# A change to a kernel

A Trainium2 kernel in raw Bass. Each change is traced through the code before it is run; then its result is given, and at the end why.

## The inputs

From the reference program:

~~~python
D_MODEL = 1024
BATCH = 1
SEQ = 1024
DEPTH = 1
MIX_WIDTH = D_MODEL
PLE_DIM = 256
DA_WIDTH = MIX_WIDTH // 2
DA_HEADS = 4
DA_V_DIM = DA_WIDTH // DA_HEADS
DA_HEAD_DIM = DA_V_DIM // 2
ROT_DIM = DA_HEAD_DIM // 4
ROPE_THETA = 500000.0
Q_BLOCK = 128
HG_WIDTH = MIX_WIDTH - DA_WIDTH
HG_HEADS = 4
HG_KEY_DIM = HG_WIDTH // HG_HEADS
HG_VAL_DIM = HG_WIDTH // HG_HEADS
CHUNK = 64
D_FF = 2816
CONV_WIDTH = 3
EPS = 1e-6
IN_SPLIT_SIZES = (
    DA_HEADS * 2 * DA_HEAD_DIM,
    DA_HEADS * 2 * DA_HEAD_DIM,
    DA_HEADS * DA_V_DIM,
    HG_HEADS * HG_KEY_DIM,
    HG_HEADS * HG_KEY_DIM,
    HG_HEADS * HG_KEY_DIM,
    HG_HEADS * HG_VAL_DIM,
    HG_HEADS * HG_VAL_DIM,
)
IN_COLS = sum(IN_SPLIT_SIZES)
IN_SPLIT_POINTS = tuple(int(c) for c in np.cumsum(IN_SPLIT_SIZES)[:-1])
HEAD_DIM = 64
CONV_HEADS = 4
ATTN_HEADS = 8
SGU_HEADS = 4
CONV_W = CONV_HEADS * HEAD_DIM
ATTN_W = ATTN_HEADS * HEAD_DIM
SGU_W = SGU_HEADS * HEAD_DIM
D_MIX = CONV_W + ATTN_W + SGU_W
def setup_inputs(seed=0):
    out = dict(first_inputs(seed))
    for name, value in second_inputs(seed + 1).items():
        if name != "x":
            out[name + "_2"] = value
    return out
def setup_inputs(seed=0):
    import zlib
    import numpy as np
    out = dict(_drawn_inputs(seed))
    spreads = {}
    factors = {'lam_q1': 64.0,
     'hg_lb_gamma': 3.104,
     'ffn_conv_b': 5.149,
     'norm_ple_g': 6.537,
     'q_norm_g_2': 5.144,
     'k_norm_g_2': 7.132,
     'sgu_norm_g_2': 6.376,
     'sgu_b_2': 4.696,
     'norm3_g_2': 36.358}
    for name, (base, spread) in spreads.items():
        noise = np.random.default_rng([zlib.crc32(name.encode()), seed]).standard_normal(out[name].shape)
        drawn = base * np.exp(spread * noise) if base else spread * noise
        out[name] = jnp.asarray(drawn.astype(out[name].dtype))
    for name, factor in factors.items():
        out[name] = (out[name] * factor).astype(out[name].dtype)
    return out
~~~

## The kernel

This version passes the check below. Parts that the changes do not touch are left out, as marked.

~~~python
import itertools
from contextlib import ExitStack
import numpy as np
import concourse.bass as bass
from concourse import mybir
F32 = mybir.dt.float32
F32R = mybir.dt.float32r
I32 = mybir.dt.int32
ALU = mybir.AluOpType
ACT = mybir.ActivationFunctionType
AX_X = mybir.AxisListType.X
P = 128
T = 1024
HALF = 512
KT = 8
# ... lines 16 to 54 left out
U_SU = U_CV1 + 3
U_OUT2 = U_SU + 2
U_PLE2 = U_OUT2 + KT
# ... lines 58 to 76 left out
E_A22, E_S1, E_S3, E_A11, E_S2, E_A12, E_S4 = range(7)
B_OF = ("T4", "T1", "T3", "B11", "T2", "B21", "B22")
BANK = (0, 1, 2, 3, 4, 3, 4)
BANK_FIRST = (0, 4, 1, 6, 5, 6, 5)
PRE = 5
COMB = {"T4": 0, "T1": 1, "T3": 2, "T2": 3}
# ... lines 83 to 89 stand in the diff
        self.entry0, self.full0, self.pair0, self.group0 = entry0, full0, pair0, group0
        self.n_pairs = groups * pairs
        self.first_due, self.second_due = DUE[turn]
        self.full = 7 * self.n_pairs + 2 * KT * groups
        self.kinds = []
# ... lines 95 to 103 left out
        self.index = {kind: n for n, kind in enumerate(self.kinds)}
        self.slot = [(order if n < switch else late_order)[n % 4] for n in range(self.entries)]
        self.before = [max([m for m in range(n) if self.slot[m] == self.slot[n]], default=None)
                       for n in range(self.entries)]
    def begins(self, q):
        return q % self.pairs == 0 and q > 0
    def place(self, e):
        return self.slot[e - self.entry0]
    def downs_before(self, q, i):
        g = q // self.pairs
        return g if q % self.pairs or i >= PRE else max(g - 1, 0)
    def entry(self, q, i):
        return self.entry0 + self.index["pair", q, i]
    def down_entry(self, g, c):
        return self.entry0 + self.index["down", g, c]
# ... lines 119 to 125 stand in the diff
    def emb_done(self, v, h):
        return 2 * KT * self.turn + KT * v + 4 * h + 4
    def emb_loads(self, v):
        return self.pair0 + self.n_pairs + 2 * self.turn + v + 1
def first_loads(ff, q, g=None, c=None):
    before = 0 if ff is FF1 else FF1.n_pairs + 2 * FF1.groups
# ... lines 132 to 136 left out
DUE = ((E_S3, E_A11), (E_A22, E_S1))
# ... lines 138 to 142 left out
def half_no(u, hf):
    return 2 * u + hf + 1
# ... lines 145 to 147 left out
def filling(u0, n, slots, nk=KT, first=0, end=None):
    steps = [(u, hf, k) for u in range(u0, u0 + n) for hf in range(2) for k in range(nk)][first:end]
# ... lines 150 to 187 left out
def bass_two_blocks(nc, io):
    ctx = ExitStack()
    with ctx:
# ... lines 191 to 206 left out
        TMP = 188 * KB
# ... lines 208 to 210 left out
        ss = at("ss", T, TMP + 8256 + 4096)
# ... lines 212 to 297 left out
        p_raw = [at(f"p_raw{k}", T, S0 + o * KB) for k, o in enumerate((32, 56))]
        e_hi = at("e_hi", (PT, T), S0 + 40 * KB, F32R)
        e_lo_ = [at(f"e_lo_{k}", T, S0 + o * KB, F32R) for k, o in enumerate((32, 56))]
# ... lines 301 to 305 left out
        class Operands:
            def __init__(self, name, places, hidden, squares):
                self.comb = [[at(f"{name}_comb{n}{j}", (4, HALF), pl[n] * KB, F32R) for n in range(2)]
                             for j, pl in enumerate(places)]
                self.stage = [at(f"{name}_stage{j}", (4, HALF), pl[1] * KB) for j, pl in enumerate(places)]
                self.lower = [[at(f"{name}_lower{n}{j}", T, pl[2 + n] * KB, F32R) for n in range(2)]
                              for j, pl in enumerate(places)]
                self.first = [[at(f"{name}_first{n}{j}", HALF, pl[4 + n] * KB, F32R) for n in range(2)]
                              for j, pl in enumerate(places)]
# ... lines 315 to 317 left out
            def block(self, name, j, low):
                if name == "B11":
                    return self.first[j][low][:, :]
                if name in ("B21", "B22"):
                    c = HALF * (name == "B22")
# ... lines 323 to 331 stand in the diff
        asum = at("asum", HALF, TMP + 8256)
        pad = at("pad", 1032, TMP)
        uv = at("uv", (2, HALF), TMP + 4128)
        uv_row = uv[:, :, :].rearrange("p a b -> p (a b)")
        conv = at("conv", T, TMP + 8256 + 4096)
# ... lines 337 to 350 left out
        acc_free = sem("acc_free")
# ... lines 352 to 357 left out
        ss_ready = sem("ss_ready")
# ... lines 359 to 441 left out
        t_stage = sem("t_stage")
        t_hi = sem("t_hi")
        t_lo = sem("t_lo")
# ... lines 445 to 473 left out
        def _(sp_):
# ... lines 475 to 498 left out
            def swap_rows(h, i):
                t = 1 - i
                sp_.wait_ge(acc_free, half_no(U_DA + 3 * h + i, 1))
# ... lines 502 to 538 left out
            def weights(name, u0, n, cols=(T, T), first=0, skip=0):
                src = io[name]
# ... lines 541 to 585 left out
            def load_chunk(ff, name, g, c):
# ... lines 587 to 596 left out
                src = io[name][g, :, c * HALF:(c + 1) * HALF]
# ... lines 598 to 768 left out
        def _(pe):
            mm = nc.tensor.matmul
            def k_step(u, hf, k, s, hi, lo, nk, bank=None, free=None):
# ... lines 772 to 776 left out
                elif k == 0 and bank == hf and not (isinstance(u, int) and half_no(u, hf) <= 2):
                    pe.wait_ge(acc_free, half_no(u, hf) - 2)
# ... lines 779 to 786 left out
            def gemm_half(u, hf, s, hi, lo, nk, wait_k=None, first=0, end=None):
# ... lines 788 to 794 left out
            def fill_out(slot):
                for u, hf, k in slot:
# ... lines 797 to 801 left out
                    if k == 0:
                        if hf == 0:
                            pe.wait_ge(w_split, u + 1)
                        pe.wait_ge(acc_free, half_no(u, hf) - (4 if 0 < j < 7 else 2))
# ... lines 806 to 813 left out
            def gated_half(u, hf, k):
                if k == 0 and hf == 0:
                    pe.wait_ge(w_split, u + 1)
                if k == 0:
                    pe.wait_ge(acc_free, half_no(u, hf) - (4 if u > U_OUTH else 2))
# ... lines 819 to 826 left out
            def gemm(u, s, hi, lo, nk, wait_k=None):
                gemm_half(u, 0, s, hi, lo, nk, wait_k)
                gemm_half(u, 1, s, hi, lo, nk)
            def gemm_loop(u0, n, hi, lo, nk, wait_k=None, first=0):
                with pe.Fori(first, n // 2, 1) as i:
                    for s in range(2):
                        gemm(u0 + 2 * i + s, s, hi, lo, nk, wait_k if s == 0 else None)
# ... lines 834 to 850 left out
            def row_sums(src, first=0, more=False):
                for half, ones in enumerate((lower_rows, upper_rows)):
                    for r in range(4):
                        c = 2 * r + half
                        last = mm(ps[32 * r:32 * r + 32, 7, first:first + P], ones, src[:, c * P:(c + 1) * P],
                                  start=half == 0, stop=half == 1 and not more, skip_group_check=True)
                if more:
                    for r in range(4):
                        last = mm(ps[32 * r:32 * r + 32, 7, first:first + P], guard[:, 32 * r:32 * r + 32],
                                  ident[:, :], start=False, stop=True, skip_group_check=True)
                last.then_inc(st_sum, 1)
# ... lines 862 to 878 left out
            def product_step(ff, of, q, i, j, bank, start, stop, done):
                r = ff.place(ff.entry(q, i))
                w = slice(j * P, (j + 1) * P)
                wh, wl = ring(w_hi, r)[:, w], ring(w_lo, r)[:, w]
                hi, lo = of.block(B_OF[i], j, 0), of.block(B_OF[i], j, 1)
                mm(ps[:, bank, :], wh, hi, start=start, stop=False, skip_group_check=True)
                mm(ps[:, bank, :], wh, lo, start=False, stop=False, skip_group_check=True)
                last = mm(ps[:, bank, :], wl, hi, start=False, stop=stop, skip_group_check=True)
                if done:
                    last.then_inc(f_full, 1)
# ... lines 889 to 903 left out
            def downward(ff, of, g):
                for c in range(4):
                    r = ff.place(ff.down_entry(g, c))
                    pe.wait_ge(e_lo, ff.down_entry(g, c) + 1)
                    for t in range(2):
                        for hf in range(2):
# ... lines 910 to 914 left out
                            for k in range(NB):
# ... lines 916 to 919 left out
                                hi, lo = of.hidden[0][k][:, cols], of.hidden[1][k][:, cols]
                                mm(ps[:, bank, :], wh, hi, start=(k == 0), stop=False)
                                mm(ps[:, bank, :], wh, lo, start=False, stop=False)
                                last = mm(ps[:, bank, :], wl, hi, start=False, stop=(k == NB - 1))
                            last.then_inc(f_full, 1)
            def embed(ff, v):
                n = ff.pair0 + ff.n_pairs - 1
                for h in range(2):
                    r = ff.place(ff.emb_entry(v, h))
                    pe.wait_ge(e_lo, ff.emb_entry(v, h) + 1)
                    for t in range(2):
                        for hf in range(2):
# ... lines 932 to 946 left out
                            for k in range(PT):
                                if e == 0:
                                    pe.wait_ge(p_lo, 2 * ff.turn + k + 1)
                                last = mm(out, ring(w_hi, r)[:, w[k]], e_lo_[k][:, c], start=False,
# ... lines 951 to 958 stand in the diff
                            if i in (0, 2):
# ... lines 960 to 979 stand in the diff
                downward(ff, of, ff.groups - 1)
                embed(ff, 1)
            for k in range(KT + 2):
                if k < KT:
# ... lines 984 to 989 left out
                if k == KT:
                    pe.wait_ge(param_in, 32)
                    pe.wait_ge(ss_ready, KT)
                    row_sums(ss)
# ... lines 994 to 1034 left out
            def values_turned(h):
                pe.wait_ge(acc_free, half_no(U_DA + 3 * h + 2, 1))
# ... lines 1037 to 1041 left out
            for t in (1, 0):
                pe.wait_ge(acc_free, half_no(U_DA + 1 - t, 1))
# ... lines 1044 to 1083 left out
            for h in range(HEADS):
# ... lines 1085 to 1095 left out
                pe.wait_ge(acc_free, half_no(u + 3, 1))
# ... lines 1097 to 1139 left out
                if h + 1 == HEADS:
                    pe.wait_ge(acc_free, half_no(U_OUT + 5, 1))
# ... lines 1142 to 1338 left out
        def _(dve):
            tt = nc.vector.tensor_tensor
            ts = nc.vector.tensor_scalar
            stt = nc.vector.scalar_tensor_tensor
            steps = [0]
            def step(ins):
                ins.then_inc(dve_step, 1)
                steps[0] += 1
                dve.wait_ge(dve_step, steps[0])
            def col(name, j=0, n=1):
                return vec[:, bass.ds(VEC[name] + j, n)]
# ... lines 1350 to 1484 left out
            def low(h, t, m):
                dve.wait_ge(qk_high, 4 * h + 2 * (1 - t) + m + 1)
                r, o = slice(64 * m, 64 * m + 64), slice(64 * (1 - m), 64 * (1 - m) + 64)
                hi = (dkk if t else dqs)[h % 2][m][r, :].bitcast(F32)
# ... lines 1489 to 1553 left out
            def mix_low(k, lo, hi):
                dve.wait_ge(f_hi, F_MIX + k + 1)
                tt(lo[:, :], mix[:, k, :], hi[:, :].bitcast(F32), ALU.subtract).then_inc(f_lo, 1)
            def add_part(slot):
                for u, hf in finished(slot, HEADS):
                    k, c = u - U_OUT, slice(hf * HALF, (hf + 1) * HALF)
                    dve.wait_ge(acc_full, half_no(u, hf))
                    dve.wait_ge(x_in[k], 32)
                    tt(xpart[k][:, c], ps[:, out_bank(k, hf), :], xpart[k][:, c], ALU.add).then_inc(acc_free, 1)
            def weights_low(u):
                dve.wait_ge(w_hi_done, u + 1)
                tt(w_lo[:, u % 2, :], w_raw[:, u % 2, :], w_hi[:, u % 2, :].bitcast(F32),
                   ALU.subtract).then_inc(w_split, 1)
            for h in range(HEADS):
# ... lines 1568 to 1578 left out
                def decay_pairs(l):
                    src, first = decays(l)
# ... lines 1581 to 1626 left out
                def decay(l, g):
                    hs, n = 1 << l, HALF >> (l + 1)
                    src, first = decays(l)
# ... lines 1630 to 1665 left out
                for d in range(2):
# ... lines 1667 to 1671 left out
                    for a, c in zip(order[:-1], order[1:]):
# ... lines 1673 to 1676 left out
                        else:
                            ins = stt(dst, hk[:, d, a * P:(a + 1) * P],
# ... lines 1679 to 1695 left out
            def rest(k):
                dve.wait_ge(f_hi, F_MIX2 + k + 1)
                tt(b_lo[:, k, :], mix[:, k, :], b_hi[:, k, :].bitcast(F32), ALU.subtract).then_inc(f_lo, 1)
            def add_to_x(u, k, old=None, bank=0):
                for hf in range(2):
                    c = slice(hf * HALF, (hf + 1) * HALF)
                    dve.wait_ge(acc_full, half_no(u, hf))
                    tt(x[:, k, c], ps[:, bank + hf, :], x[:, k, c] if old is None else old[:, c],
                       ALU.add).then_inc(acc_free, 1)
            def staged(of, jj, gain):
                k, k4 = jj, jj + KPAIR
                gk, g4 = col(gain, k), col(gain, k4)
                a, b = x[:, k, :], x[:, k4, :]
                t1, t2, t3, t4 = (of.stage[jj][:, COMB[t], :] for t in ("T1", "T2", "T3", "T4"))
                step(ts(t3, a[:, HALF:T], gk, None, ALU.mult))
                step(stt(t1, a[:, 0:HALF], gk, t3, ALU.mult, ALU.subtract))
# ... lines 1712 to 1720 stand in the diff
                if jj < 2:
                    lower_low(of, which, jj, gain)
                dve.wait_ge(t_hi, t0 + 3)
                tt(of.comb[jj][1][:, :, :], of.stage[jj][:, :, :], of.comb[jj][0][:, :, :].bitcast(F32),
# ... lines 1725 to 1731 stand in the diff
                for n in range(first, end):
                    dve.wait_ge(sq_ready, q + n + 1)
                    if n:
                        dve.wait_ge(ss_ready, q + n)
                    else:
                        dve.wait_ge(ss_zero, 1)
                    tt(ss[:, :], ss[:, :], late_sq[turn][n % 2][:, :], ALU.add).then_inc(ss_ready, 1)
            def out_projection(u0, turn, of, gain):
                def scaled(k):
                    dve.wait_ge(x_in[k], 16 * turn)
                    step(stt(x[:, k, :], x[:, k, :], col("final", k), rstd[:, :], ALU.mult, ALU.mult))
                nc.vector.memset(ss[:, :], 0.0).then_inc(ss_zero, 1)
                dve.wait_ge(xf_ready, 2)
                scaled(KORD[0])
                for n in range(KT):
# ... lines 1747 to 1749 left out
                    elif n == 5:
                        scaled(KORD[6])
                        scaled(KORD[7])
                    dve.wait_ge(acc_free, half_no(u0 + n, 1))
                    if n in (2, 4):
                        lows(of, 1, n // 2 - 1, gain)
                    elif n in (1, 3):
                        staged(of, n // 2, gain)
                    elif n == 5:
# ... lines 1759 to 1766 stand in the diff
            def add_down(ff, g, n):
                u, hf = n // 2, n % 2
                c = slice(hf * HALF, (hf + 1) * HALF)
                dve.wait_ge(f_full, ff.down_done(g, n))
                tt(x[:, u, c], ps[:, 5 + (2 * KT * (ff.group0 + g) + n) % 3, :], x[:, u, c],
                   ALU.add).then_inc(x_add, 1)
            def last_down(ff, h, gain):
                g = ff.groups - 1
                def low(k):
                    dve.wait_ge(h_hi, h + k + 1)
                    stt(a_lo[:, k, :], x[:, k, :], col(gain, k), a_hi[:, k, :].bitcast(F32), ALU.mult,
                        ALU.subtract).then_inc(h_lo, 1)
                dve.wait_ge(hid_lo, NB * (ff.group0 + g) + NB)
                nc.vector.memset(ss[:, :], 0.0).then_inc(ss_zero, 1)
# ... lines 1781 to 1788 left out
            def lower_row(ff, q, first, second, between=(lambda n: None)):
                n = 7 * (ff.pair0 + q)
                bk = BANK if q else BANK_FIRST
# ... lines 1792 to 1798 left out
                tt(first, ps[:, bk[E_A22], :], second, ALU.add).then_inc(f_read, 1)
                between(1)
                tt(second, second, ps[:, bk[E_S1], :], ALU.subtract).then_inc(f_read, 1)
                tt(uv[:, 1, :], uv[:, 0, :], ps[:, bk[E_S1], :], ALU.subtract).then_inc(f_read, 1)
                between(2)
                dve.wait_ge(f_read, n + 5)
            def hidden_low(of, n, k, src):
                dve.wait_ge(hid_hi, n + 1)
                tt(of.hidden[1][k][:, :], src, of.hidden[0][k][:, :].bitcast(F32), ALU.subtract).then_inc(hid_lo, 1)
# ... lines 1808 to 1811 left out
                        add_down(ff, q // ff.pairs - 1, j)
                return some
            nc.vector.memset(ss[:, :], 0.0).then_inc(ss_zero, 1)
            for n in range(KT):
                k = KORD[n]
# ... lines 1817 to 1827 stand in the diff
            for at_ in (0, T + 1):
                step(nc.vector.memset(pad[:, at_:at_ + 1], 0.0))
            def gated_tile(q):
                n = 7 * q
                bk = BANK if q else BANK_FIRST
# ... lines 1833 to 1850 left out
                step(ts(conv[:, :], pad[:, 0:T], col("conv_w0", q), col("conv_b", q), ALU.mult, ALU.add))
                some(2)
                step(stt(conv[:, :], gate, col("conv_w1", q), conv[:, :], ALU.mult, ALU.add))
                some(2)
                stt(conv[:, :], pad[:, 2:T + 2], col("conv_w2", q), conv[:, :], ALU.mult,
# ... lines 1856 to 1867 left out
            def final_low(k):
                dve.wait_ge(h_hi, H_1 + k + 1)
                stt(a_lo[:, k, :], x[:, k, :], dcol("fin_n1", k), a_hi[:, k, :].bitcast(F32), ALU.mult,
                    ALU.subtract).then_inc(h_lo, 1)
            def add_squares(k):
                dve.wait_ge(sq_ready, Q_1 + k + 1)
                tt(fss[:, :, :], fss[:, :, :], (fsq, fsq2)[k == KT - 2][:, :, :], ALU.add).then_inc(ss_ready, 1)
                dve.wait_ge(ss_ready, Q_1 + k + 1)
            def embedding(u0, turn, rs):
# ... lines 1877 to 1879 left out
                dve.wait_ge(ss_ready, Q_PLE + KT if turn == 0 else Q_3 + KT)
# ... lines 1881 to 1908 left out
            ts(fin, ps[:, 7, 0:P], 1.0 / T, EPS, ALU.mult, ALU.add).then_inc(st_var, 1)
# ... lines 1910 to 1914 left out
            ts(both, both, EPS, None, ALU.add).then_inc(st_var, 1)
# ... lines 1916 to 1972 left out
            def short_conv(j):
                dve.wait_ge(acc_free, half_no((U_CV1 if j else U_CV) + 2, 1))
# ... lines 1975 to 2048 left out
        def _(act):
            def av(out, in_, f, **kw):
                return nc.scalar.activation(out, in_, f, **kw)
            steps = [0]
            def step(ins):
                ins.then_inc(act_step, 1)
                steps[0] += 1
                act.wait_ge(act_step, steps[0])
# ... lines 2057 to 2059 left out
            def col(name, j=0, n=1):
                return vec[:, VEC[name] + j:VEC[name] + j + n]
# ... lines 2062 to 2099 left out
            for k in range(2):
                first_high(k)
                act.wait_ge(w_in[k], 16)
                av(w_hi[:, k, :], w_raw[:, k, :], ACT.Copy).then_inc(w_hi_done, 1)
# ... lines 2104 to 2122 left out
            def turned(h, qt, r):
# ... lines 2124 to 2127 left out
                av(dwt[:, r, :], ps[:, 6, :], ACT.Copy).then_inc(wt_ready, 1)
                if r == 1 and qt == 3:
                    output_half(h, 0)
            def output_half(h, hf):
                act.wait_ge(o_mm, KT * h + 4 * hf + 4)
                av(mix[:, h, hf * HALF:(hf + 1) * HALF], ps[:, 7, :], ACT.Copy).then_inc(o_out, 1)
            def high_q(h, m):
                act.wait_ge(qk_ready, 2 * h + 2)
                r = slice(64 * m, 64 * m + 64)
                av(dqs[h % 2][m][r, :], dq[h % 2][r, 0, :], ACT.Copy).then_inc(qk_high, 1)
            def high_k(h, m):
# ... lines 2139 to 2141 left out
                av(dkk[h % 2][m][r, :], dq[h % 2][r, 1, :], ACT.Copy).then_inc(qk_high, 1)
            def value_rows(h):
# ... lines 2144 to 2146 left out
                av(dvt[:, :, :], banks(4).rearrange("p (c e) -> p c e", c=KT), ACT.Copy).then_inc(v_ready, 1)
# ... lines 2148 to 2152 left out
            for m in range(2):
                r = slice(64 * m, 64 * m + 64)
                av(dqz[m][r, :], dq[0][r, 0, :], ACT.Copy).then_inc(z_in, 16)
# ... lines 2156 to 2180 left out
            def mix_high(k, hi):
                act.wait_ge(mix_ready, max(k + 1, HEADS))
                av(hi[:, :], mix[:, k, :], ACT.Copy).then_inc(f_hi, 1)
            def weights_high(u):
                act.wait_ge(w_in[u % 2], 16 * (u // 2 + 1))
                act.wait_ge(acc_full, half_no(u - 2, 1))
                av(w_hi[:, u % 2, :], w_raw[:, u % 2, :], ACT.Copy).then_inc(w_hi_done, 1)
            for h in range(HEADS):
                u = U_HG + 5 * h
                hzh = hz[h % 2]
                for d in range(2):
                    act.wait_ge(acc_free, half_no(u + 1 + d, 1))
                    av(hf_[:, d, :], hzh[d][:, :], ACT.Sigmoid).then_inc(sig_done, 1)
                    av(hk[:, d, :], hzh[d][:, :], ACT.Sigmoid, scale=-1.0).then_inc(sig_done, 1)
# ... lines 2195 to 2199 left out
                av(hvt[:, :, :], banks(2).rearrange("p (c e) -> p c e", c=KT), ACT.Copy).then_inc(v_ready, 1)
                if h + 1 < HEADS:
                    weights_high(u + 5)
                for l in range(LEVELS):
                    for g in range(2):
# ... lines 2205 to 2209 left out
                        av(hkd_flat[:, g * HALF:(g + 1) * HALF].rearrange("p (n h t) -> p n h t", h=2, t=hs),
                           halves(hk, l, g * HALF, HALF), ACT.Copy).then_inc(k_joined, 1)
# ... lines 2212 to 2216 left out
                for d in range(2):
# ... lines 2218 to 2220 left out
                    av(hkd[:, :, :], banks(2).rearrange("p (c e) -> p c e", c=KT),
                       ACT.Copy).then_inc(kdt_ready, 1)
# ... lines 2223 to 2229 left out
                act.wait_ge(acc_free, half_no(u + 4, 1))
                av(hg[:, :], hg[:, :], ACT.Silu).then_inc(silu_done, 1)
                act.wait_ge(ho_mm, h + 1)
                av(mix[:, HEADS + h, :], banks(6), ACT.Copy).then_inc(ho_out, 1)
# ... lines 2234 to 2236 left out
            def rounded(first, last, m):
                act.wait_ge(mix_ready, m)
                for k in range(first, last):
                    av(b_hi[:, k, :], mix[:, k, :], ACT.Copy).then_inc(f_hi, 1)
# ... lines 2241 to 2244 left out
            def prep_due(ff, q, gain, k):
                act.wait_ge(x_add, 2 * KT * (ff.group0 + ff.groups - 1) + 2 * k + 2)
                av(a_hi[:, k, :], x[:, k, :], ACT.Copy, scale=col(gain, k)).then_inc(h_hi, 1)
# ... lines 2248 to 2250 left out
                act.wait_ge(ss_ready, q + k - 1)
                av(sq[:, k % 2, 0:T], x[:, k, :], ACT.Square).then_inc(sq_ready, 1)
            def square_of(q, n, u):
                act.wait_ge(acc_free, half_no(u, 1))
                if n >= 2:
                    act.wait_ge(ss_ready, q + n - 1)
                av(sq[:, n % 2, 0:T], x[:, KORD[n], :], ACT.Square).then_inc(sq_ready, 1)
            def late_square(turn, n):
                q = (Q_FFN, Q_2)[turn]
                if n >= SQ_POOL[turn] + 2:
                    act.wait_ge(ss_ready, q + n - 1)
                av(late_sq[turn][n % 2][:, :], x[:, KORD[n], :], ACT.Square).then_inc(sq_ready, 1)
            def highs(of, jj, gain):
                av(of.first[jj][0][:, :], x[:, jj, 0:HALF], ACT.Copy, scale=col(gain, jj)).then_inc(t_hi, 1)
                av(of.lower[jj][0][:, :], x[:, jj + KPAIR, :], ACT.Copy, scale=col(gain, jj + KPAIR)).then_inc(t_hi, 1)
            def output_weights_high(u, cols):
                act.wait_ge(w_split, u)
# ... lines 2268 to 2275 stand in the diff
                av(e_hi[:, k, :], p_raw[k][:, :], ACT.Copy).then_inc(p_hi, 1)
            def leave_embedding(turn, e):
                k, hf = e // 2, e % 2
                act.wait_ge(e_mm, 2 * KT * turn + e + 1)
                av(emb[k][:, hf * HALF:(hf + 1) * HALF], ps[:, 2 * (e // KT) + e % 3, :], ACT.Copy).then_inc(e_out, 1)
            def entry_high(ff, e):
# ... lines 2282 to 2285 left out
                if before is not None:
# ... lines 2287 to 2289 left out
                    elif held == "down":
# ... lines 2291 to 2294 left out
                if kind == "emb":
                    act.wait_ge(quarter_in[2 + i], 16 * ff.emb_loads(q))
                    src = quarter[2 + i]
                elif kind == "down" and i % 2:
                    act.wait_ge(quarter_in[0], 16 * first_loads(ff, None, q, i))
                    src = quarter[0]
                elif kind == "down":
                    act.wait_ge(chunk_in, 16 * (2 * (ff.group0 + q) + i // 2 + 1))
                    src = chunk[:, :]
                elif i == E_A11:
                    act.wait_ge(quarter_in[0], 16 * first_loads(ff, q))
                    src = quarter[0]
                elif i == E_A12:
                    act.wait_ge(quarter_in[1], 16 * (n + 1))
                    src = quarter[1]
                elif i == E_A22:
                    act.wait_ge(quarter_in[3], 16 * (n + 2 * ff.turn + 1))
                    src = quarter[3]
                elif i == E_S3:
                    act.wait_ge(s_ready, 4 * n + 2)
                    src = quarter[2]
                else:
                    act.wait_ge(s_ready, 4 * n + {E_S1: 1, E_S2: 3, E_S4: 4}[i])
                    src = asum[:, :]
                av(ring(w_hi, ff.place(e)), src, ACT.Copy).then_inc(e_hi_done, 1)
            def copy_first(ff, q):
                act.wait_ge(f_full, ff.done(q, E_A11))
                if q == 0:
                    act.wait_ge(ss_ready, (Q_2 if ff.turn else Q_FFN) + SQ_POOL[ff.turn])
                elif ff.turn:
# ... lines 2325 to 2327 left out
                bk = BANK if q else BANK_FIRST
                av(uv[:, 0, :], ps[:, bk[E_A11], :], ACT.Copy).then_inc(p1_out, 1)
# ... lines 2330 to 2332 left out
            def gated_high(q):
                act.wait_ge(hid_ready, q + 1)
                av(of1.hidden[0][q % NB][:, :], conv[:, :], ACT.Copy).then_inc(hid_hi, 1)
            def squared_high(q, k):
                n = FF1.n_pairs + NB * q + k
                src = uv_row if k else pad[:, 0:T]
                act.wait_ge(hid_ready, n + 1)
                av(src, src, ACT.Square).then_inc(hid_sq, 1)
                act.wait_ge(hid_sq, NB * q + k + 1)
                av(of2.hidden[0][k][:, :], src, ACT.Copy).then_inc(hid_hi, 1)
            def feed_forward(ff, first_part, second_part, n_stat):
                for q in range(ff.n_pairs):
                    for i in range(7):
# ... lines 2346 to 2352 stand in the diff
                        if q and i == ff.second_due:
                            second_part(q - 1)
                        if i == (E_S2 if q else E_S1):
                            copy_first(ff, q)
                        if q + 1 == ff.n_pairs and i in (E_S2, E_A12):
# ... lines 2358 to 2364 left out
            def last_down(ff, q, gain, u0):
                e = ff.down_entry(ff.groups - 1, 0)
                for k in range(KT):
                    if k in (1, 3):
                        entry_high(ff, e + 4 + k // 2)
                    prep_due(ff, q, gain, k)
# ... lines 2371 to 2373 left out
                av(w_hi[:, 0, :], w_raw[:, 0, :], ACT.Copy).then_inc(w_hi_done, 1)
# ... lines 2375 to 2378 left out
                av(w_hi[:, 1, :], w_raw[:, 1, :], ACT.Copy).then_inc(w_hi_done, 1)
# ... lines 2380 to 2383 left out
            for n in range(KT):
                if n + 2 < KT:
                    output_weights_high(U_OUTH + n + 2, HALF)
                elif n == KT - 2:
                    entry_high(FF1, 1)
                else:
# ... lines 2390 to 2402 stand in the diff
            n_last = FF1.n_pairs - 1
            leave_embedding(0, 0)
            leave_embedding(0, 1)
            gelu(n_last)
            leave_embedding(0, 2)
# ... lines 2408 to 2415 left out
            def final_high(k):
                if k < KT - 1:
                    act.wait_ge(a_free, k + 1)
                av(a_hi[:, k, :], x[:, k, :], ACT.Copy, scale=dcol("fin_n1", k)).then_inc(h_hi, 1)
            def embedding(u0, turn, n):
                row_sqrt(n)
                keep_rstd(n)
                for k in range(KT):
                    for hf in range(2):
                        c = slice(hf * HALF, (hf + 1) * HALF)
                        act.wait_ge(acc_free, half_no(u0 + k, hf))
# ... lines 2427 to 2435 left out
                    else:
                        if k == KT - 1:
                            final_high(KT - 1)
                            act.wait_ge(ss_ready, Q_1 + KT - 2)
                        to = fsq2 if k == KT - 2 else fsq
                        av(to[:, 0, :], x[:, k, :], ACT.Square)
                        av(to[:, 1, :], x[:, k, :], ACT.Square, scale=col("final", k)).then_inc(sq_ready, 1)
# ... lines 2443 to 2452 left out
            def betas(p, n, hh, rest):
# ... lines 2454 to 2457 left out
                if rest:
                    if s >= 2:
                        act.wait_ge(scanned, 2 * (s - 2) + hh + 1)
                    av(sb[:, 2 * (s % 2) + hh, 0:w], z, ACT.Sigmoid, scale=-1.0).then_inc(sb_done, 1)
# ... lines 2462 to 2466 left out
            def turned_weights(p, n, hh):
# ... lines 2468 to 2472 left out
                av(swt[:, 2 * (s % 2) + hh, 0:w], ps[:, 6, 0:w], ACT.Copy).then_inc(swt_ready, 1)
            def out_rows(p, n):
                j, _, _, masked = SEGS[n]
                if j % 4 == 3 and (j < 4 or not masked):
                    act.wait_ge(so_mm, 2 * (NSEG * p + n) + 2)
                    c = slice(j // 4 * HALF, (j // 4 + 1) * HALF)
                    av(mix[:, 2 + p, c], ps[:, 7, :], ACT.Copy).then_inc(so_out, 1)
            def square(p, t):
                act.wait_ge(acc_free, half_no(U_SB + 3 * p + t, 1))
                act.wait_ge(st_sum, N_QK + p)
                av((c_buf, ss)[t][:, :], sk[p % 2][:, t, :], ACT.Square).then_inc(sq_qk, 1)
            for p in range(HEADS):
                if p == 0:
# ... lines 2486 to 2488 left out
                    av(rstd_f[:, :], banks(2), ACT.Copy).then_inc(xf_ready, 1)
                head_sqrt(N_QK + p)
                act.wait_ge(x_out, 16 * KT)
                for n in range(NSEG + 2):
# ... lines 2493 to 2495 left out
                    if n == 0:
                        act.wait_ge(sv_tr, p + 1)
                        av(svt[:, :, :], banks(6).rearrange("p (c e) -> p c e", c=KT),
                           ACT.Copy).then_inc(sv_ready, 1)
# ... lines 2500 to 2516 left out
            for j in range(2):
                act.wait_ge(acc_free, half_no(U_SV + j, 1))
# ... lines 2519 to 2521 left out
                av((c_buf, ss)[j][:, :], gv[:, j, :], ACT.Square).then_inc(g_sq, 1)
            head_sqrt(N_SG)
            for j in range(2):
                act.wait_ge(g_tr, j + 1)
                av(gvt[:, j, :, :], banks(6 - 4 * j).rearrange("p (c e) -> p c e", c=KT),
                   ACT.Copy).then_inc(gt_ready, 1)
            for j in range(2):
                act.wait_ge(acc_free, half_no(U_SU + j, 1))
                av(gu[:, j, :], gu[:, j, :], ACT.Gelu).then_inc(gelu_done, 1)
                output_weights_high(U_OUT2 + j, T)
# ... lines 2532 to 2534 left out
                else:
                    act.wait_ge(xf_ready, 1)
                    av(rstd[:, :], rstd_f[:, :], ACT.Copy).then_inc(xf_ready, 1)
                    rounded(7, 8, 2 * HEADS + 4)
            load_x(x_back)
            for n in range(KT - 2):
                output_weights_high(U_OUT2 + n + 2, T)
                square_of(Q_2, n, U_OUT2 + n)
                if n in (1, 3):
                    highs(of2, n // 2, "norm2")
                elif n in (2, 4):
                    combined_high(of2, 1, n // 2 - 1)
            act.wait_ge(b_free, 1)
            entry_high(FF2, FF2.entry0)
            entry_high(FF2, FF2.entry0 + 1)
            highs(of2, 2, "norm2")
            combined_high(of2, 1, 2)
# ... lines 2552 to 2560 stand in the diff
            feed_forward(FF2, lambda q: squared_high(q, 0), lambda q: squared_high(q, 1), N_2)
            squared_high(n_last, 0)
            leave_embedding(1, 0)
            leave_embedding(1, 1)
# ... lines 2565 to 2600 left out
def kernel(**inputs):
# ... lines 2602 to 2662 left out
    io = {k: nc.dram_tensor(f"in_{k}", a.shape, mybir.dt.from_np(a.dtype), kind="ExternalInput").ap()
          for k, a in arrays.items()}
    io["out"] = nc.dram_tensor("out_x", (P, KT, T), F32, kind="ExternalOutput").ap()
# ... lines 2666 to 2669 left out
~~~

## The check

Each version is built for the chip and then run in the instruction-level simulator with its race detector on. The run must end, and the outputs must be finite and agree with the reference within bounds. A version can fail by a data race, a semaphore race, a deadlock, NaN or inf, wrong values, a read of memory that it has not written, or a refusal by the build. The simulator fills memory that was never written with NaN and refuses most reads of bytes that still belong to an earlier tile.

## Change 1, to the kernel above

~~~diff
--- before.py
+++ after.py
@@ -83,7 +83,14 @@
 KORD = (0, 4, 1, 5, 2, 6, 3, 7)
 KPAIR = KT // 2
 SQ_POOL = (0, 6)
-T_USED = (3, 6, 8, 10)
+T_USED = (3, 6, 8)
+LAST_J = ((3, 9), (1, 10), (2, 11), (0, 12))
+FIRST_DONE = (3, 1, 2, 0, 4, 5, 6)
+T_LO = 14
+def t_highs(which, jj):
+    return (3 * KPAIR + 2) * which + 3 * jj
+def t_stages(which, jj):
+    return (KPAIR + 2) * which + jj
 class Plan:
     def __init__(self, turn, groups, pairs, entry0, full0, pair0, group0, order, late_order, switch):
         self.turn, self.groups, self.pairs = turn, groups, pairs
@@ -119,7 +126,8 @@
     def emb_entry(self, v, h):
         return self.entry0 + self.index["emb", v, h]
     def done(self, q, i):
-        return self.full0 + 7 * q + i + 1 + 2 * KT * self.downs_before(q, i)
+        place = i if q else FIRST_DONE.index(i)
+        return self.full0 + 7 * q + place + 1 + 2 * KT * self.downs_before(q, i)
     def down_done(self, g, n):
         pairs = 7 * self.pairs * (g + 1) + (PRE if g + 1 < self.groups else 0)
         return self.full0 + pairs + 2 * KT * g + n + 1
@@ -323,9 +331,9 @@
                     return self.lower[j][low][:, c:c + HALF]
                 return self.comb[j][low][:, COMB[name], :]
         of1 = Operands("fa", ((0, 8, 32, 36, 40, 42), (120, 24, 64, 44, 84, 86), (48, 104, 16, 92, 20, 22),
-                              (56, 96, 76, 68, 72, 74)), ((88, 80), (112, 116)), (112, 116))
+                              (56, -15, 76, 68, -7, -5)), ((88, 80), (112, 116)), (112, 116))
         of2 = Operands("fb", ((0, 8, 16, 20, 24, 26), (28, 36, 44, 48, 52, 54), (56, 96, 72, 76, 64, 66),
-                              (104, 120, 80, 84, 68, 70)), ((88, 92), (112, 116)), (88, 92))
+                              (104, -15, 80, 84, -7, -5)), ((88, 92), (112, 116)), (88, 92))
         late_sq = [of1.square, of2.square]
         quarter = [w_raw[:, i // 2, i % 2 * HALF:(i % 2 + 1) * HALF] for i in range(4)]
         chunk = at("chunk", HALF, TMP + 8256 + 2048)
@@ -951,8 +959,8 @@
                                           stop=(k == PT - 1))
                             last.then_inc(e_mm, 1)
             def feed_forward(ff, of, u_last, n_stat, ss_count):
-                t0 = 3 * KPAIR * ff.turn
-                for first, end in ((0, 2), (2, 3), (3, 4)):
+                t0 = T_LO * ff.turn
+                for first, end in ((0, 2), (2, 3)):
                     for i in range(4):
                         if first == 0:
                             pe.wait_ge(e_lo, ff.entry(0, i) + 1)
@@ -960,20 +968,26 @@
                                 pe.wait_ge(acc_free, half_no(u_last - 1, i // 2))
                         for j in range(first, end):
                             pe.wait_ge(t_lo, t0 + T_USED[j])
-                            product_step(ff, of, 0, i, j, BANK_FIRST[i], j == 0, j == KPAIR - 1 and i != 3,
-                                         j == KPAIR - 1)
+                            product_step(ff, of, 0, i, j, BANK_FIRST[i], j == 0, False, False)
+                for i, used in LAST_J:
+                    pe.wait_ge(t_lo, t0 + used)
+                    product_step(ff, of, 0, i, KPAIR - 1, BANK_FIRST[i], False, i != 3, True)
                 product(ff, of, 0, 4)
-                pe.wait_ge(t_lo, t0 + 3 * KPAIR)
+                pe.wait_ge(t_lo, t0 + T_LO)
                 product(ff, of, 0, 5)
                 product(ff, of, 0, 6)
-                pe.wait_ge(ss_ready, ss_count)
-                row_sums(ss)
+                if ff.turn:
+                    pe.wait_ge(ss_ready, ss_count)
+                    row_sums(ss)
                 for q in range(1, ff.n_pairs):
                     for i in range(7):
                         if i == PRE and ff.begins(q):
                             downward(ff, of, q // ff.pairs - 1)
                         product(ff, of, q, i)
-                        if q == 1 and i == 0:
+                        if q == 1 and i == 0 and ff.turn == 0:
+                            pe.wait_ge(ss_ready, ss_count)
+                            row_sums(ss)
+                        if q == 1 and i == 1 - ff.turn:
                             pe.wait_ge(acc_free, half_no(u_last, 1))
                             row_bcast(n_stat, 2)
                 embed(ff, 0)
@@ -1712,9 +1726,33 @@
                 step(stt(t2, b[:, HALF:T], g4, t1, ALU.mult, ALU.add))
                 step(stt(t3, b[:, HALF:T], g4, t3, ALU.mult, ALU.subtract))
                 stt(t4, b[:, 0:HALF], g4, t2, ALU.mult, ALU.subtract).then_inc(t_stage, 1)
+            def first_stage(of, gain):
+                gk, a = col(gain, KPAIR - 1), x[:, KPAIR - 1, :]
+                t1, t3 = (of.stage[KPAIR - 1][:, COMB[t], :] for t in ("T1", "T3"))
+                step(ts(t3, a[:, HALF:T], gk, None, ALU.mult))
+                stt(t1, a[:, 0:HALF], gk, t3, ALU.mult, ALU.subtract).then_inc(t_stage, 1)
+            def second_stage(of, which, gain):
+                g4, b = col(gain, KT - 1), x[:, KT - 1, :]
+                t1, t2, t3, t4 = (of.stage[KPAIR - 1][:, COMB[t], :] for t in ("T1", "T2", "T3", "T4"))
+                dve.wait_ge(t_stage, t_stages(which, KPAIR - 1) + 1)
+                stt(t3, b[:, HALF:T], g4, t3, ALU.mult, ALU.subtract)
+                stt(t2, b[:, HALF:T], g4, t1, ALU.mult, ALU.add).then_inc(t_stage, 1)
+                dve.wait_ge(t_stage, t_stages(which, KPAIR - 1) + 2)
+                stt(t4, b[:, 0:HALF], g4, t2, ALU.mult, ALU.subtract).then_inc(t_stage, 1)
+            def last_lows(of, which, gain):
+                jj = KPAIR - 1
+                t0 = t_highs(which, jj)
+                hi, lo, src = of.comb[jj][0], of.comb[jj][1], of.stage[jj]
+                dve.wait_ge(t_hi, t0 + 1)
+                stt(of.first[jj][1][:, :], x[:, jj, 0:HALF], col(gain, jj), of.first[jj][0][:, :].bitcast(F32),
+                    ALU.mult, ALU.subtract).then_inc(t_lo, 1)
+                dve.wait_ge(t_stage, t_stages(which, jj) + 3)
+                for n, (a, b) in enumerate(((1, 2), (2, 4), (0, 1))):
+                    dve.wait_ge(t_hi, t0 + 2 + n)
+                    tt(lo[:, a:b, :], src[:, a:b, :], hi[:, a:b, :].bitcast(F32), ALU.subtract).then_inc(t_lo, 1)
             def lows(of, which, jj, gain):
                 k = jj
-                t0 = 3 * (KPAIR * which + jj)
+                t0 = t_highs(which, jj)
                 dve.wait_ge(t_hi, t0 + 1)
                 stt(of.first[jj][1][:, :], x[:, k, 0:HALF], col(gain, k), of.first[jj][0][:, :].bitcast(F32),
                     ALU.mult, ALU.subtract).then_inc(t_lo, 1)
@@ -1725,7 +1763,7 @@
                    ALU.subtract).then_inc(t_lo, 1)
             def lower_low(of, which, jj, gain):
                 k4 = jj + KPAIR
-                dve.wait_ge(t_hi, 3 * (KPAIR * which + jj) + 2)
+                dve.wait_ge(t_hi, t_highs(which, jj) + (2 if jj + 1 < KPAIR else 5))
                 stt(of.lower[jj][1][:, :], x[:, k4, :], col(gain, k4), of.lower[jj][0][:, :].bitcast(F32),
                     ALU.mult, ALU.subtract).then_inc(t_lo, 1)
             def late_sums(turn, q, first, end):
@@ -1759,8 +1797,10 @@
                         dve.wait_ge(b_free, 1)
                         staged(of, 2, gain)
                         lows(of, 1, 2, gain)
-                staged(of, 3, gain)
-                lows(of, 1, 3, gain)
+                    elif n == 6:
+                        first_stage(of, gain)
+                second_stage(of, 1, gain)
+                last_lows(of, 1, gain)
                 for jj in (2, 3):
                     lower_low(of, 1, jj, gain)
                 late_sums(1, Q_2, SQ_POOL[1], KT)
@@ -1817,11 +1857,15 @@
                 dve.wait_ge(acc_free, half_no(U_OUT + n, 1))
                 add_to_x(U_OUTH + n, k, xpart[n], 2 * (n % 2))
                 dve.wait_ge(acc_free, half_no(U_OUTH + n, 1))
-                if n % 2:
+                if n == KT - 2:
+                    first_stage(of1, "norm_ffn")
+                if n == KT - 1:
+                    second_stage(of1, 0, "norm_ffn")
+                elif n % 2:
                     staged(of1, n // 2, "norm_ffn")
                 elif n:
                     lows(of1, 0, n // 2 - 1, "norm_ffn")
-            lows(of1, 0, KPAIR - 1, "norm_ffn")
+            last_lows(of1, 0, "norm_ffn")
             for jj in (2, 3):
                 lower_low(of1, 0, jj, "norm_ffn")
             late_sums(0, Q_FFN, 0, 5)
@@ -2268,8 +2312,17 @@
                 act.wait_ge(w_in[u % 2], 16 * (u // 2 + 1))
                 act.wait_ge(acc_full, half_no(u - 2, 1))
                 av(w_hi[:, u % 2, 0:cols], w_raw[:, u % 2, 0:cols], ACT.Copy).then_inc(w_hi_done, 1)
+            def first_high_of(of, jj, gain):
+                av(of.first[jj][0][:, :], x[:, jj, 0:HALF], ACT.Copy, scale=col(gain, jj)).then_inc(t_hi, 1)
+            def lower_high_of(of, jj, gain):
+                av(of.lower[jj][0][:, :], x[:, jj + KPAIR, :], ACT.Copy, scale=col(gain, jj + KPAIR)).then_inc(t_hi, 1)
+            def last_high(of, which, n):
+                a, b = ((1, 2), (2, 4), (0, 1))[n]
+                jj = KPAIR - 1
+                act.wait_ge(t_stage, t_stages(which, jj) + n + 1)
+                av(of.comb[jj][0][:, a:b, :], of.stage[jj][:, a:b, :], ACT.Copy).then_inc(t_hi, 1)
             def combined_high(of, which, jj):
-                act.wait_ge(t_stage, KPAIR * which + jj + 1)
+                act.wait_ge(t_stage, t_stages(which, jj) + 1)
                 av(of.comb[jj][0][:, :, :], of.stage[jj][:, :, :], ACT.Copy).then_inc(t_hi, 1)
             def round_embedding(turn, k):
                 act.wait_ge(p_in[k], 16 * (turn + 1))
@@ -2346,7 +2399,7 @@
                         if i == PRE and ff.begins(q):
                             for c in range(4):
                                 entry_high(ff, ff.down_entry(q // ff.pairs - 1, c) + 4)
-                        if q == 1 and i == E_A22:
+                        if q == 1 and i == (E_S1, E_A22)[ff.turn]:
                             keep_rstd(n_stat, 2)
                         if q and i == ff.first_due:
                             first_part(q - 1)
@@ -2390,13 +2443,18 @@
                     act.wait_ge(acc_full, half_no(U_OUTH + n, 1))
                     entry_high(FF1, 3)
                 act.wait_ge(acc_free, half_no(U_OUTH + n, 1))
-                if n % 2:
+                if n == KT - 1:
+                    last_high(of1, 0, 1)
+                    last_high(of1, 0, 2)
+                    lower_high_of(of1, KPAIR - 1, "norm_ffn")
+                elif n % 2:
                     highs(of1, n // 2, "norm_ffn")
                 elif n:
                     combined_high(of1, 0, n // 2 - 1)
                 if n == KT - 2:
                     entry_high(FF1, 2)
-            combined_high(of1, 0, KPAIR - 1)
+                    first_high_of(of1, KPAIR - 1, "norm_ffn")
+                    last_high(of1, 0, 0)
             for n in range(2):
                 late_square(0, n)
             feed_forward(FF1, gelu, gated_high, N_FFN)
@@ -2552,9 +2610,12 @@
             act.wait_ge(acc_full, half_no(U_OUT2 + KT - 1, 1))
             entry_high(FF2, FF2.entry0 + 2)
             entry_high(FF2, FF2.entry0 + 3)
+            act.wait_ge(acc_free, half_no(U_OUT2 + KT - 2, 1))
+            first_high_of(of2, 3, "norm2")
+            for n in range(3):
+                last_high(of2, 1, n)
             act.wait_ge(acc_free, half_no(U_OUT2 + KT - 1, 1))
-            highs(of2, 3, "norm2")
-            combined_high(of2, 1, 3)
+            lower_high_of(of2, 3, "norm2")
             for n in range(SQ_POOL[1], KT):
                 late_square(1, n)
             n_last = FF2.n_pairs - 1
~~~

### Trace

1. Hunks, in order.
- Constants: `T_USED` shortened; `LAST_J`, `FIRST_DONE`, `T_LO = 14`, `t_highs`, `t_stages` added (semaphores t_hi, t_lo, t_stage).
- `Plan.done`: the f_full position for pair 0 is permuted.
- `Operands`: for j = 3, stage/comb-low goes to -15 KB, and `first` goes to -7 and -5 KB.
- PE `feed_forward`: j = 3 is taken out of the i loop; `row_sums` (bank 7) moves for turn 0; `row_bcast` moves to i = 1 for turn 0.
- DVE: `first_stage`, `second_stage`, `last_lows`; new bases in `lows` and `lower_low`.
- DVE callers: `out_projection` and the first-block loop.
- ACT: `first_high_of`, `lower_high_of`, `last_high`; new base in `combined_high`.
- ACT: `keep_rstd` goes to E_S1 for turn 0; both ACT callers change.

2. t_stage count. Block 0: `staged` at n = 1, 3, 5 gives 1, 2, 3. `first_stage` at n = 6 gives 4. `second_stage` gives 5 and 6. `t_stages(0, 3)` = 3, so `last_high` waits 4, 5, 6, and `second_stage` itself waits 4 and then 5. Block 1 starts at KPAIR + 2 = 6: the staged calls give 7, 8, 9 and the last pair gives 10, 11, 12. `t_stages(1, 3)` = 9 and the waits are 10, 11, 12. The counts agree.

3. t_hi count. Block 0 on ACT: highs and combined for jj = 0, 1, 2 give 9, with combined(2) at n = 6 before `first_high_of`. Then first = 10, T1 slice = 11, slices 2:4 = 12, slice 0 = 13, lower = 14. `t_highs(0, 3)` = 9. `last_lows` waits 10, then 11, 12, 13; `lower_low` for jj = 3 waits 9 + 5 = 14, and for jj = 2 waits 6 + 2 = 8. Block 1 starts at 14, with the same order: first, three `last_high`, lower. This closes on `(3 * KPAIR + 2) * which`.

4. t_lo count. `lows` adds 3, 3 and 2 for jj = 0, 1, 2, giving 3, 6, 8 = `T_USED`. `last_lows` gives 9 (first), 10 (slice 1), 11 (slices 2:4), 12 (slice 0). `lower_low` for 2 and 3 gives 13 and 14. `LAST_J` pairs: i = 3 is B11, which needs 9; i = 1 is T1, COMB 1, which needs 10; i = 2 is T3, COMB 2, which needs 11; i = 0 is T4, COMB 0, which needs 12. Product 4 uses T2 (COMB 3), already low at 11. Products 5 and 6 use B21 and B22 from `lower`, after `T_LO`. All increments come from DVE, whose queue is strict FIFO per the Trainium skill's PSUM page. No wait can be met by a wrong increment.

5. Does the split compute the same values? `first_stage`: t3 = a_hi·gk, t1 = a_lo·gk − t3. `second_stage`: t3 = b_hi·g4 − t3, t2 = b_hi·g4 + t1, t4 = b_lo·g4 − t2. These are the formulas of `staged`; t3 is updated before t2, but t2 reads only t1. The same-engine read of t1 waits for `t_stages + 1`; the read of t2 waits for `+ 2`. t3's first write goes through `step`, which waits. The last t3 write has no increment of its own, but the following t2 carries one and the queue is FIFO.

6. In-place hazard: `stage[j]` and `comb[j][1]` share `pl[1]`. Is a stage slice overwritten by its low part while still read? `last_lows` waits `t_stages + 3` (t4 done, so t1 and t2 have been read by DVE) and then, per slice, the t_hi of the ACT copy of that slice. ACT reading slice 1 meanwhile overlaps only DVE writes to slices 2, 3 and 0. Closed by `dve.wait_ge(t_hi, t0 + 2 + n)`.

7. Source rows. KORD[6] = 3 and KORD[7] = 7. `first_stage` and `first_high_of` read x[3], after `acc_free` of unit 6; `second_stage` and `lower_high_of` read x[7], after unit 7. In block 2, ACT waits U_OUT2 + 6 and then U_OUT2 + 7; `last_high(1)` in between waits on DVE's `second_stage`, which depends on PE's unit 7 and not on ACT's later lines. No cycle.

8. f_full order. The last steps run i = 3, 1, 2, 0, each with done = True. `FIRST_DONE.index` gives 3→0, 1→1, 2→2, 0→3, and 4, 5, 6 stay. `copy_first` asks `done(0, E_A11)` = full0 + 1, which is correct. Starts are at j = 0 in banks 0, 4, 1, 6, which are four different banks, so interleaving the groups clears no other group's bits.

9. Turn 0 statistics. PE now does product(1, 0), `row_sums`, product(1, 1), `row_bcast`. Is there a cycle through ACT or DVE? ACT reaches `keep_rstd` at (1, E_S1) and `first_part(0)` only at E_S3, so rstd still precedes the first gelu. Four ring slots mean that entries for (1, 0) and (1, 1) take slots freed by earlier pair-0 products. DVE's order around its wait on st_sum is left out, so this is not proved. Bank 2 is next used by product(1, 2), after `row_bcast`, in PE order; the wait inside `product` is left out.

10. `conv` and `ss` share TMP + 8256 + 4096. Can DVE write `conv` for tile 0 before the later `row_sums` has read `ss`? A tile that needs rstd comes after `keep_rstd`, which follows `row_bcast`, and that follows `row_sums` on PE. The exact wait in `gated_tile` is left out, but ACT's `first_part(0)` runs after `keep_rstd`. No break is visible.

11. Early writes. Stage 3 is now written at n = 6 while PE may still run unit 7. The places that would be exposed, stage at 96 / 120 and, in block 1, `first` at 72, are among those moved; `lower` at 76, 68 / 80, 84 is still written after unit 7. In block 2, comb high at 104 is written after `act.wait_ge(acc_full, half_no(U_OUT2 + KT - 1, 1))`, when unit 7's products are done. In block 1, comb high at 56 (slice 1) is written at n = 6, and the owner of 58–60 KB during unit 7 is left out.

12. Are negative offsets legal? Stage occupies -15 to -7 KB (4·512·4 = 8 KB), and the two `first` tiles occupy -7 to -5 and -5 to -3: no overlap with each other. The same `at` takes `TMP = 188 * KB`, so zero is whatever base `at` adds, which is left out. The visible top, TMP + 16448 bytes, is about 204 KB. The SBUF page gives 224 KiB active with 16 KiB set aside for DMA descriptors, so a base above zero with 12 KB beneath it is possible; a base of zero would be refused. Who else uses those bytes is not printed.

13. Weighing. Every printed count, slice and in-place dependence closes. The open places are the base under the negative offsets, the tenancy of 56 KB at n = 6, and DVE's order around `row_sums`. The riskiest new access is the in-place low part of stage 3, closed by the t_hi wait. The offsets look fitted to just the buffers whose write moved early, so the forecast is a pass, with a race or a refusal over that space as the main alternative.

Verdict before the run: it passes the check (chance of passing: 66 in 100).

### Result

The version passed the check. It also gave the right result on a Trainium2 chip.

## Why change 1 passed

A near version failed with a data race:

~~~text
RaceCondition: Single-core race (core 0)
WRITE(fa_comb13_185) without proper synchronization with prior op READ(fa_stage3_189) which is DVE instruction #778, but this WRITE is only synchronized with DVE instructions through #777.
[cut]
~~~

From that version to this one:

~~~diff
--- before.py
+++ after.py
@@ -977,4 +977,7 @@
                 product(ff, of, 0, 5)
                 product(ff, of, 0, 6)
+                if ff.turn:
+                    pe.wait_ge(ss_ready, ss_count)
+                    row_sums(ss)
                 for q in range(1, ff.n_pairs):
                     for i in range(7):
@@ -982,8 +985,8 @@
                             downward(ff, of, q // ff.pairs - 1)
                         product(ff, of, q, i)
-                        if q == 1 and i == 0:
+                        if q == 1 and i == 0 and ff.turn == 0:
                             pe.wait_ge(ss_ready, ss_count)
                             row_sums(ss)
-                        if q == 1 and i == 1:
+                        if q == 1 and i == 1 - ff.turn:
                             pe.wait_ge(acc_free, half_no(u_last, 1))
                             row_bcast(n_stat, 2)
@@ -1744,4 +1747,5 @@
                 stt(of.first[jj][1][:, :], x[:, jj, 0:HALF], col(gain, jj), of.first[jj][0][:, :].bitcast(F32),
                     ALU.mult, ALU.subtract).then_inc(t_lo, 1)
+                dve.wait_ge(t_stage, t_stages(which, jj) + 3)
                 for n, (a, b) in enumerate(((1, 2), (2, 4), (0, 1))):
                     dve.wait_ge(t_hi, t0 + 2 + n)
@@ -2396,5 +2400,5 @@
                             for c in range(4):
                                 entry_high(ff, ff.down_entry(q // ff.pairs - 1, c) + 4)
-                        if q == 1 and i == E_S1:
+                        if q == 1 and i == (E_S1, E_A22)[ff.turn]:
                             keep_rstd(n_stat, 2)
                         if q and i == ff.first_due:
~~~

The easiest place to break was the in-place low part: `stage[3]` and `comb[3][1]` share `pl[1]`. `second_stage` ends with an `stt` that writes t4 and reads t2, slice 3. `last_lows` then writes `lo[:, 2:4, :]` over that slice.

Its wait for t_hi at `t0 + 3` is met by ACT's `last_high` for n = 1. That call itself waits only for `t_stages(which, jj) + 2`, the t2 write, so t_hi says nothing about t4. The line that orders the read is `dve.wait_ge(t_stage, t_stages(which, jj) + 3)`, counted by t4's own increment.

The near version lacked this line and raced. The message names a write of `fa_comb13_185` against a read of `fa_stage3_189` by DVE #778, with DVE known only through #777. Likely #777 is the t2 `stt`, #778 the t4 `stt`, and the write is slices 2:4.

The rule that the message supports: on DVE, an earlier access counts as ordered only through a completion that was waited for, or an explicit drain. The passing version ran clean in the simulator, and its chip run gave the right result. The near version on a chip: not run.

The trace in hindsight. The forecast was right. Step 6 decided it: "`last_lows` waits `t_stages + 3` (t4 done, so t1 and t2 have been read by DVE)".

Step 13 is false in "closed by the t_hi wait": the near version had that wait and still raced; the t_stage wait closes t4's read. The last sentence of step 6 credits the same t_hi wait, which closes ACT's reads but not t4's read of slice 3 before the write of slices 2:4.

Step 12 is false in "with 12 KB beneath it": -15 KB needs 15 KB beneath the base; 12 KB is the size of the three tiles.

Steps 9 to 12 rested partly on left-out lines: DVE's order around `row_sums`, the wait in `gated_tile`, the owner of 58–60 KB, the base inside `at`. The build and simulator pass settle these for the checker; the chip's right result shows no harm in that run.

To carry over. When an in-place stage is split into slices that another engine copies separately, check that each overwrite waits for every reader of its slice, including the same engine's last reader. The copy's semaphore covers the copy, the earlier compute of its engine and what that engine had waited for by then, not a read on another engine that it had not waited for.
